# A change to a kernel

A Trainium2 kernel in raw Bass. Each change is traced through the code before it is run; then its result is given, and at the end why.

## The inputs

From the reference program:

~~~python
D_MODEL = 1024
BATCH = 1
SEQ = 256
DEPTH = 2
N_MIXERS = 2
N_LAYERS_A = (DEPTH + 1) // 2
N_LAYERS_B = DEPTH // 2
FOX_HEADS = 16
FOX_HEAD_DIM = D_MODEL // FOX_HEADS
Q_BLOCK = 128
FOX_IN = 4 * D_MODEL + FOX_HEADS
RET_HEADS = 4
RET_QK_DIM = D_MODEL // RET_HEADS
RET_V_DIM = 2 * D_MODEL // RET_HEADS
RET_CHUNK = 128
RET_IN = 2 * RET_HEADS * RET_QK_DIM + 2 * RET_HEADS * RET_V_DIM
N_GROUPS = 4
EXPERTS_PER_GROUP = 8
N_EXPERTS = N_GROUPS * EXPERTS_PER_GROUP
TOP_K = 2
EXPERT_FF = D_MODEL // 2
MOE_BLOCK = 128
EPS = 1e-6
NEG_INF = -1e30
ROPE_BASE = 10000.0
F32 = jnp.float32
CTX_LEN = 256
GRID_W = 64
MLSTM_HEADS = 4
MLSTM_HEAD_DIM = D_MODEL // 8
MLSTM_WIDTH = MLSTM_HEADS * MLSTM_HEAD_DIM
MLSTM_CHUNK = 128
FORGET_BIAS = 4.0
SGU_GROUPS = 4
SGU_WIDTH = D_MODEL // 4
SGU_CHUNK = 128
CONV_WIDTH = D_MODEL // 4
CONV_K = 31
MIX_WIDTH = MLSTM_WIDTH + SGU_WIDTH + CONV_WIDTH
FFN_HIDDEN = int(math.ceil(8 * D_MODEL / 3 / 256)) * 256
Q_OFF = 0
def setup_inputs(seed=0):
    out = dict(first_inputs(seed))
    for name, value in second_inputs(seed + 1).items():
        if name != "x":
            out[name + "_2"] = value
    return out
def setup_inputs(seed=0):
    import zlib
    import numpy as np
    out = dict(_drawn_inputs(seed))
    spreads = {}
    factors = {'ret_gn_gain': 4.829,
     'norm_mix': 3.15,
     'router_group_b': 5.827,
     'router_expert_b': 5.181,
     'norm1_g_2': 5.398,
     'mlstm_g_2': 39.253,
     'sgu_ln_g_2': 8.0,
     'sgu_ln_b_2': 8.0,
     'sgu_b_2': 8.0,
     'conv_b_2': 8.0,
     'conv_ln_g_2': 50.571,
     'conv_ln_b_2': 42.326,
     'norm2_g_2': 6.537,
     'final_g_2': 8.921}
    for name, (base, spread) in spreads.items():
        noise = np.random.default_rng([zlib.crc32(name.encode()), seed]).standard_normal(out[name].shape)
        drawn = base * np.exp(spread * noise) if base else spread * noise
        out[name] = __import__('jax').numpy.asarray(drawn.astype(out[name].dtype))
    for name, factor in factors.items():
        out[name] = (out[name] * factor).astype(out[name].dtype)
    return out
~~~

## The kernel

This version passes the check below. Parts that the changes do not touch are left out, as marked.

~~~python
import contextlib
from contextlib import ExitStack
import numpy as np
import concourse.bass as bass
from concourse import mybir
F32 = mybir.dt.float32
I32 = mybir.dt.int32
F32R = mybir.dt.float32r
ALU = mybir.AluOpType
ACT = mybir.ActivationFunctionType
AX = mybir.AxisListType
MUL, ADD, SUB, MAX, MIN = ALU.mult, ALU.add, ALU.subtract, ALU.max, ALU.min
P = 128
DM = 1024
KC = DM // P
T = 256
EPS = 1e-6
NEG = -1e30
NE = 32
# ... lines 20 to 50 left out
    def up(self, key, by=1):
        self.n += by
        assert not self.final or self.value[key] == self.n, (key, self.n)
        assert self.final or key not in self.value, key
        self.value[key] = self.n
        return self.sem, by
    def at(self, key):
        return self.sem, (self.value[key] if self.final else 1)
class Turns:
    def __init__(self, items, kept):
        self.items, self.at, self.spot, self.past, self.gone = items, 0, {}, {}, {}
        self.now = [None] * len(items)
        self.held = set()
        kept.append(self)
    def rewind(self):
        self.at, self.now = 0, [None] * len(self.items)
    def next(self, key):
        while self.at in self.held:
            self.at = (self.at + 1) % len(self.items)
        i = self.at
        self.at = (i + 1) % len(self.items)
        self.past[key], self.now[i] = self.now[i], key
        self.spot[key] = i
        return self.items[i]
    def __getitem__(self, key):
        return self.items[self.spot.get(key, 0)]
    def hold(self, key):
        self.held.add(self.spot[key])
    def release(self, key):
        self.held.discard(self.spot[key])
    def free(self, key, *events):
        self.gone.setdefault(key, [])
        self.gone[key] += [v for v in events if v not in self.gone[key]]
    def freed(self, key):
        return self.gone.get(self.past[key], [])
# ... lines 86 to 88 left out
    def then_inc(self, *_):
        return self
# ... lines 91 to 97 left out
def bc(ap, shape, *axes):
    for x in axes:
        ap = ap.unsqueeze(x)
    return ap.to_broadcast(shape)
def build(nc, A):
    ctx = ExitStack()
    with ctx:
        kept, sigs, names = [], {}, [0]
        def sig(name):
            if name not in sigs:
                sigs[name] = Sig(ctx.enter_context(nc.semaphore(name)))
            return sigs[name]
# ... lines 110 to 128 left out
        banks = Turns([ctx.enter_context(nc.psum_tensor(f"bank{i}", [P, 512], F32)) for i in range(8)], kept)
# ... lines 130 to 137 left out
        eps, ones, ident = V("eps"), V("ones"), V("ident")
# ... lines 139 to 143 left out
        ev_a, ev_v = sig("gemm_out_act"), sig("gemm_out_dve")
# ... lines 145 to 189 left out
            def free(self, key, *events):
                self.gone[key] = list(events)
# ... lines 192 to 211 left out
            def next(self, key):
                self.group([key])
                return self[key]
# ... lines 215 to 223 left out
            def free(self, key, *events):
                self.gone[key] = list(events)
            def freed(self, key):
                return [v for k in self.past[key] for v in self.gone.get(k, [])]
# ... lines 228 to 246 left out
        class Gemm:
# ... lines 248 to 268 left out
            def out(self, j, o, u):
                return (self.name, j, o, u)
# ... lines 271 to 299 left out
                    dve.tensor_tensor(low.bitcast(F32R), src, high, SUB).then_inc(*lo.up(it["key"]))
# ... lines 301 to 304 left out
            def pe(self, pe):
                for it in self.items:
# ... lines 307 to 328 left out
                    for u in it["outs"]:
# ... lines 330 to 336 left out
                        for k in range(m):
# ... lines 338 to 347 left out
                            for q, (a, b) in enumerate(three):
                                stop = it["end"] and closes and k == m - 1 and q == 2 and jb["bias"] is None
                                done = pe.matmul(out, a.bitcast(F32R), b.bitcast(F32R), start=it["start"] and k == 0 and q == 0 and not halves, stop=stop)
                        if it["end"] and jb["bias"] is not None:
                            done = pe.matmul(out, jb["bias"][1], jb["bias"][0][:, it["o"]:it["o"] + n], start=False, stop=closes)
# ... lines 353 to 360 left out
            def evict(self, e, which, ev, it):
# ... lines 362 to 364 left out
                for u in it["outs"]:
                    key = self.out(it["j"], it["o"], u)
                    ps = self.bk[key][0:min(P, it["n"]), 0:jb["outs"]] if jb["moving"] else self.bk[key][:, 0:it["n"]]
# ... lines 368 to 389 left out
            def act(self, act):
                ahead = len(self.pairs.items)
                for it in self.items:
                    self.act_high(act, it["at"] + ahead)
                    yield it
                    self.evict(act, "a", ev_a, it)
            def dve(self, dve):
                ahead = len(self.pairs.items)
                for it in self.items:
                    self.dve_low(dve, it["at"] + ahead)
                    yield it
                    self.evict(dve, "v", ev_v, it)
        def job(W, K, N, x, outs, xw, moving=True, bias=None, wide=512, fill=None, back=False, **evac):
# ... lines 403 to 408 left out
        class Norm:
# ... lines 410 to 481 left out
            def done(self, c):
# ... lines 483 to 524 left out
            def act(self, act, c):
                events_wait(act, self.ready(c))
                if c >= 2:
                    act.wait_ge(*early_p.at((self.name, c - 2)))
                act.activation(self.scratch[c % 2], self.x[:, c, :], ACT.Square).then_inc(*early_a.up((self.name, c)))
            def pe(self, pe, c):
                if c == 0:
                    banks.held.add(7)
                    banks.next(self.name)
                    banks.held.discard(7)
                    banks.hold(self.name)
                    for s, k in banks.freed(self.name):
                        pe.wait_ge(*s.at(k))
                pe.wait_ge(*early_a.at((self.name, c)))
                s, k = (csum, self.name) if c == KC - 1 else (early_p, (self.name, c))
                pe.matmul(banks[self.name][:, 0:self.n], ones, self.scratch[c % 2], start=c == 0, stop=c == KC - 1).then_inc(*s.up(k))
# ... lines 541 to 545 left out
            def act(self, act, c):
                events_wait(act, self.ready(c))
                act.activation(self.scratch[c], self.x[:, c, :], ACT.Square).then_inc(*early_a.up((self.name, c)))
# ... lines 549 to 566 left out
            def pe(self, pe, c):
                if c < KC - 1:
                    return
                self.turn(pe, 0)
                banks.next(self.name)
                for s, k in banks.freed(self.name):
                    pe.wait_ge(*s.at(k))
                pe.wait_ge(*early_p.at((self.name, c - 1)))
                for a in range(2):
                    for q in (c - 1, c):
                        if q == c:
                            pe.wait_ge(*early_a.at((self.name, c)))
                        n = pe.matmul(banks[self.name][:, a:a + 1], self.scratch[q][:, a * P:(a + 1) * P], ones[:, 0:1], start=q < c, stop=q == c)
                n.then_inc(*csum.up(self.name))
# ... lines 581 to 602 left out
        class Modulation:
# ... lines 604 to 646 left out
            def act(self, act, i):
                if i == 12:
                    return
                key, L = ("mod", self.L, i), self.L
                rr = self.rows.next((L, i))
                act.wait_ge(*mod_mm.at((L, i, 1)))
                if i >= 2:
                    act.wait_ge(*mod_turn.at((L, i - 2)))
                act.activation(rr, banks[key][:, :], ACT.Copy).then_inc(*mod_row.up((L, i)))
                banks.free(key, (mod_row, (L, i)))
# ... lines 657 to 663 left out
            def dve(self, dve, i):
                if not i:
                    return
                L, key = self.L, ("turn", self.L, i - 1)
                if i == 1:
                    dve.wait_ge(*mod_set.at((L, 1)))
                b = bc(V("b_mod", 48 * L + 4 * (i - 1), 4), [P, 4, 2], 2)
                dve.wait_ge(*mod_turn.at((L, i - 1)))
                dve.tensor_tensor(self.mod[:, 4 * (i - 1):4 * i, :], banks[key][:, 0:8].rearrange("p (c v) -> p c v", v=2), b, ADD).then_inc(
                    *mod_out.up((L, i - 1)))
                banks.free(key, (mod_out, (L, i - 1)))
        class FirstNorm(Norm):
            def squares(self, e, which, half):
                for c in (4 * half + which, 4 * half + which + 2):
                    events_wait(e, self.ready(c))
                    if which:
                        e.tensor_tensor(self.sq[:, c, :], self.x[:, c, :], self.x[:, c, :], MUL).then_inc(*sq_v.up((self.name, c)))
                    else:
                        e.activation(self.sq[:, c, :], self.x[:, c, :], ACT.Square).then_inc(*sq_a.up((self.name, c)))
                if which:
                    for c in (4 * half + 1, 4 * half + 3):
                        e.wait_ge(*sq_v.at((self.name, c)))
                        e.wait_ge(*sq_a.at((self.name, c - 1)))
                        e.tensor_tensor(self.sq[:, c, :], self.sq[:, c - 1, :], self.sq[:, c, :], ADD).then_inc(*sq_v.up((self.name, c, "pair")))
# ... lines 688 to 698 left out
        def fox():
# ... lines 700 to 703 left out
            W = A["fox_w_in"][0]
            xt, tmp, rs = room("xt", KC, T), room("tmp", KC, T), room("rs", T)
            qt, kt, gt, v = room("qt", KC, T), room("kt", KC, T), room("gt", KC, T), room("v", 2, DM)
            cum, ncum, wf = room("cum", T), room("ncum", T), room("wf", KC, P)
            cum_s = room("cum_s", T)
            mod = Modulation(0, room)
# ... lines 710 to 721 left out
            X = lambda k: (xh[:, k, :], xl[:, k, :])
# ... lines 723 to 726 left out
            proj = Gemm("fox_in", room, [
# ... lines 728 to 810 left out
            def copy_in(e, i):
# ... lines 812 to 816 left out
                else:
                    e.activation(out, bank, ACT.Copy).then_inc(*x_out_a.up(("in", i)))
# ... lines 819 to 860 left out
            def out_high(act, last):
                if not last:
                    outp.act_high(act, 2)
                act.wait_ge(*av_v.at(N - 1 if last else N - 3))
                for k in chunks(last):
                    act.activation(xh[:, k, :].bitcast(F32R), ot[:, k, :], ACT.Copy).then_inc(*o_h.up(("fox", k)))
            def act(act):
# ... lines 868 to 871 left out
                act.activation(zeros.bitcast(F32R), V("zero"), ACT.Copy).then_inc(*zero_a.up("zeros"))
# ... lines 873 to 881 left out
                act.activation(rows_h.bitcast(F32R), rows, ACT.Copy).then_inc(*row_a.up("high"))
                for it in proj.act(act):
                    if it["at"] == q_end + 1:
                        act.wait_ge(*wf_in.at(64))
                        act.activation(wfh.bitcast(F32R), wf, ACT.Copy).then_inc(*fw_h.up("fox"))
                    if it["at"] == q_end + 4:
# ... lines 888 to 890 left out
                        act.activation(cum, cum, ACT.Ln, bias=ones[:, 0:1]).then_inc(*a_step.up("fox_ln"))
                events_wait(act, in_done)
                mod.setup_act(act)
                for i in range(N + 2):
# ... lines 895 to 901 left out
                    if 1 <= i <= N:
# ... lines 903 to 906 left out
                        act.activation(pt, banks[("turned", i - 1)][:, :], ACT.Copy).then_inc(*wt_a.up(i - 1))
# ... lines 908 to 917 left out
            def dve(dve):
# ... lines 919 to 932 left out
                for it in proj.dve(dve):
# ... lines 934 to 936 left out
                    if it["at"] == q_end + 4:
# ... lines 938 to 945 left out
                        dve.tensor_tensor_scan(cum, bc(ones[:, 0:1], [P, T]), ncum, 0.0, MUL, ADD).then_inc(*cum_v.up("cum"))
# ... lines 947 to 959 left out
                for i in range(N + 2):
                    if 1 <= i <= N:
# ... lines 962 to 966 left out
                        dve.tensor_tensor(s, s, bc(m[:, 4:4 + nh], [P, nh, nk], 2), MUL).then_inc(*sc_w.up(i - 1))
# ... lines 968 to 987 left out
                    if i >= 2:
# ... lines 989 to 991 left out
                        dve.tensor_tensor(ot[q0:q0 + 64, c0:c0 + nh, qb * P:(qb + 1) * P],
                                          banks[("values", i - 2)][q0:q0 + 64, 0:nh * P].rearrange("p (a t) -> p a t", a=nh),
                                          gt[q0:q0 + 64, c0:c0 + nh, qb * P:(qb + 1) * P], MUL).then_inc(*av_v.up(i - 2))
# ... lines 995 to 1010 left out
        def moe(L, before, opened, early_name, x_ready, beside, places, dense, cut):
# ... lines 1012 to 1014 left out
            xt, tmp, rs, xn = room("xt", KC, T), room("tmp", KC, T), room("rs", T), room("xn", 2, DM)
# ... lines 1016 to 1047 left out
                def up(b, k):
                    ring.load(sp, quarter("up", b, k), room, Wu[b, k * 256:(k + 1) * 256, :], 2, DM)
# ... lines 1050 to 1184 left out
            def up_act(act, b, part):
                if part < 3:
                    return
                hs = hs_b.next(K(b))
# ... lines 1189 to 1191 left out
                act.activation(hs[0:64, :], pq[K("up", b)][0:64, 0:256], ACT.Silu).then_inc(*up_a.up(K(b)))
            def up_dve(dve, b, part):
                if part < 3:
                    return
                hs = hs_b[K(b)]
                dve.wait_ge(*up_a.at(K(b)))
                dve.tensor_tensor(hs[0:64, :], hs[0:64, :], pq[K("up", b)][64:128, 0:256], MUL).then_inc(*up_v.up(K(b)))
                pq.free(K("up", b), (up_v, K(b)))
            def across_pe(pe, b):
                key, hs = K("across", b), hs_b[K(b)]
# ... lines 1202 to 1209 left out
            def across_act(act, b):
# ... lines 1211 to 1214 left out
                act.activation(ht, pq[key][:, 0:128].rearrange("p (k h s) -> p k h s", k=2, h=2), ACT.Copy).then_inc(*ac_a.up(K(b)))
# ... lines 1216 to 1258 left out
            def schedule(onehot, prepare, scatter, up, across, down, back, turns, first=0, end=NE + 2):
# ... lines 1260 to 1416 left out
            def act(act):
                events_wait(act, opened)
                norm.root(act)
                for c in range(0, KC, 2):
                    act.activation(xt[:, c, :], x[:, c, :], ACT.Copy, scale=gm[:, c:c + 1]).then_inc(*xg_a.up(K(c)))
                set_table(act, ACT.Exp)
                act.wait_ge(*lg_v.at(K("lg")))
                for i, (a, c) in enumerate(groups):
                    if i == 2:
                        act.wait_ge(*lg_v.at(K("group")))
                        act.activation(gsh, gsh, ACT.Exp).then_inc(*rt_a.up(K("group")))
                        act.wait_ge(*lg_v.at(K("pair")))
                        act.activation(ex, ex, ACT.Exp).then_inc(*rt_a.up(K("pair")))
                    act.wait_ge(*xn_p.at(K(i)))
                    act.activation(xn[:, a, c * P:(c + 4) * P], banks[K("xn", i)][:, :], ACT.Copy, scale=r_tok[:, a:a + 1]).then_inc(
                        *xn_a.up(K(i)))
                    banks.free(K("xn", i), (xn_a, K(i)))
                fs = [none, lambda q, c: prepare_out(act, q, c, True, gath_a), lambda q, b: scatter_out(act, q, b, True, dt_a),
                      lambda b, k: up_act(act, b, k), lambda b: across_act(act, b), none, none]
                turns = side["act"](act)
                run(schedule(*fs, turns, end=cut))
                run(turns)
                rest(act, fs)
            def route(dve):
                n = [0]
                def step(inst):
                    n[0] += 1
                    inst.then_inc(*v_step.up((K("route"), n[0])))
                    return n[0]
# ... lines 1446 to 1451 left out
                dve.tensor_tensor(lg_t[0:36, :], banks[K("logits")][0:36, 0:T], rs[0:36, :], MUL).then_inc(*lg_v.up(K("scaled")))
# ... lines 1453 to 1508 left out
                for a in range(2):
                    step(dve.tensor_tensor(gx[:, a, 0:NE].rearrange("p (g e) -> p g e", g=4), e2[:, 4 * a:4 * a + 4, :],
                                           bc(ohg[:, a], [P, 4, 8], 2), MUL))
# ... lines 1512 to 1522 left out
            def more_blocks(dve):
# ... lines 1524 to 1530 left out
                seq(dve.tensor_tensor_scan(pre, bc(ones[:, 0:1], [P, NE]), nb, 0.0, MUL, ADD))
                yield
                jota = bc(V("jota"), [P, NX, NE], 2)
                seq(dve.tensor_tensor(ohk, bc(pre, [P, NX, NE], 1), jota, ALU.is_gt))
# ... lines 1535 to 1537 left out
                seq(dve.tensor_tensor(ohj, bc(pre, [P, NX, NE], 1), jota, ALU.is_le))
# ... lines 1539 to 1541 left out
                seq(dve.tensor_tensor(ohk, ohj, bc(pre, [P, NX, NE], 1), MUL))
# ... lines 1543 to 1549 left out
                seq(dve.tensor_tensor(ohk, ohj, bc(iota[:, 0:NE], [P, NX, NE], 1), MUL))
# ... lines 1551 to 1559 left out
                for a in range(2):
                    seq(dve.tensor_tensor(ohk, ohj, bc(pos1[:, a], [P, NX, NE], 1), MUL))
# ... lines 1562 to 1566 left out
                    seq(dve.tensor_tensor(ohk, ohj, bc(gx[:, a, 0:NE], [P, NX, NE], 1), MUL))
# ... lines 1568 to 1571 left out
            def dve(dve):
# ... lines 1573 to 1580 left out
                for b in schedule(*fs, beside_each(turns, pieces, 5), end=cut):
# ... lines 1582 to 1596 left out
                                      x[:, 2 * i:2 * i + 2, :], ADD).then_inc(*moe_x.up(K(i)))
                    banks.free(K("acc", i), (moe_x, K(i)))
            room.close()
# ... lines 1600 to 1606 stand in the diff
            gth, gtl = room("gth", 16, T), room("gtl", 16, T)
            xh, xl = gth[:, 0:KC, :], gtl[:, 0:KC, :]
            pairs = pair_buffers(room, 4)
            W = A["ret_w_in"][0]
            tmp, rs = room("tmp", KC, T), room("rs", T)
            qt, kt, v, gt = room("qt", 4, 2, T), room("kt", 4, 2, T), room("v", 2, 2048), room("gt", 16, T)
            qf, kf = qt.rearrange("p h c t -> p (h c) t"), kt.rearrange("p h c t -> p (h c) t")
# ... lines 1614 to 1621 stand in the diff
            dec = dec.rearrange("p (h t) -> p h t", h=4)
            X = lambda k: (xh[:, k, :], xl[:, k, :])
            norm = Norm("ret", x, T, tmp, rs, x_ready)
            norm.split_to(gt[:, 0:KC, :], xh, xl, [(0, T, lambda c: g[:, c:c + 1], None)])
            proj = Gemm("ret_in", room, [
                job(W[:, 0:DM], KC, DM, X, T, norm.done, a=lambda e, j, o, n, ps: e.activation(qf[:, j, :], ps, ACT.Copy)),
# ... lines 1628 to 1634 stand in the diff
                job(A["ret_w_out"][0], 16, DM, lambda k: (gth[:, k, :], gtl[:, k, :]), T, lambda k: [(o_l, ("ret", k // 4))],
                    v=lambda e, j, o, n, ps: e.tensor_tensor(x[:, j, :], ps, x[:, j, :], ADD))], pairs)
            x_done = lambda c: [(ev_v, outp.out(0, 512 * (c // 4), c % 4))]
            early = Early("early1", x, T, [tmp[:, 0, :], tmp[:, 1, :]], x_done)
            in_done = [(ev_a, proj.out(3, 1536, 3)), (rot, ("k", 6))]
            def sp(sp):
                proj.sp(sp)
                for i in range(12):
                    mod.sp(sp, i)
                outp.sp(sp)
# ... lines 1645 to 1662 stand in the diff
            def pe(pe):
                norm.sums(pe)
                run(proj.pe(pe))
                def scores(h):
# ... lines 1667 to 1672 left out
                    for c in range(2):
                        n = pe.matmul(bank[:, T:T + P], kt[:, h, c, P:T], qt[:, h, c, P:T], start=c == 0, stop=c == 1)
                    n.then_inc(*rs_p.up(h))
# ... lines 1676 to 1681 stand in the diff
                        for s, k in banks.freed(key):
                            pe.wait_ge(*s.at(k))
                        for j in range(2):
                            o = h * 512 + (e + j) * P
                            pe.matmul(bank[:, j * T:j * T + P], v[:, 0, o:o + P], s_[:, 0:P], start=True, stop=True)
                            pe.matmul(bank[:, j * T + P:(j + 1) * T], v[:, 0, o:o + P], s_[:, P:T], start=True, stop=False)
# ... lines 1688 to 1708 stand in the diff
                norm.squares(act, 0)
                set_table(act, ACT.Sqrt)
                norm.root(act)
# ... lines 1712 to 1731 stand in the diff
                    act.activation(rs, banks[("var", h)][:, 0:T], ACT.Sqrt, bias=eps, scale=1.0 / 512).then_inc(*rn_a.up(h))
                    banks.free(("var", h), (rn_a, h))
                    act.wait_ge(*rn_v.at(h))
# ... lines 1735 to 1741 stand in the diff
                norm.squares(dve, 1)
                norm.rstd(dve)
                norm.split_dve(dve, {2: lambda: proj.dve_low(dve, 1), 4: lambda: proj.dve_low(dve, 2)})
                cosb, sinb = bc(cos, [P, 4, T], 1), bc(sin, [P, 4, T], 1)
                dve.wait_ge(*tab_in.at("tab"))
                def rotate(m, name):
                    seq = in_order(dve, rot, name)
                    a, b = m[:, :, 0, :], m[:, :, 1, :]
                    seq(dve.tensor_tensor(t4[:, 0], a, sinb, MUL))
                    seq(dve.tensor_tensor(t4[:, 1], b, sinb, MUL))
                    seq(dve.tensor_tensor(a, a, cosb, MUL))
# ... lines 1753 to 1759 stand in the diff
                            rotate(m, name)
                def scores(h):
                    s_, bank = sts.next(h), banks[("rsc", h)]
                    dve.wait_ge(*rs_p.at(h))
                    for s, k in sts.freed(h):
                        dve.wait_ge(*s.at(k))
# ... lines 1766 to 1795 stand in the diff
            return room, early.name, x_done, dict(sp=sp, pe=pe, act=act, dve=dve, pool=pool)
        gr_p, gr_a, gate_v, gate_a = sig("gate_row_mm"), sig("gate_row"), sig("gate_step"), sig("gate_act")
# ... lines 1798 to 1806 left out
        def take(pe, bk, key, whole=False):
# ... lines 1808 to 1811 left out
        def residual(L, g0, v):
            mod = mods[:, 128 * L:128 * L + 96].rearrange("p (c v) -> p c v", v=2)
            def ev(e, j, o, n, ps):
                z = xr[:, j, v * T:(v + 1) * T]
                return e.scalar_tensor_tensor(z, ps, mod[:, g0 + j, v:v + 1], z, MUL, ADD)
            return ev
        def gains(L, i, sh, v):
            mod = mods[:, 128 * L:128 * L + 96].rearrange("p (c v) -> p c v", v=2)
            gm = mods[:, 128 * L + 96:128 * L + 128].rearrange("p (i c v) -> p i c v", i=2, c=8)
            return [(0, T, lambda c: gm[:, i, c, v:v + 1], lambda c: mod[:, sh + c, v:v + 1])]
# ... lines 1822 to 1828 left out
        def mixer(L, v, get, part, room, bk, opened, npairs, wide, rate, deep, early_in=None, x_ready=None, xx=None, rs=None):
# ... lines 1830 to 1832 left out
            xs, cn, last = xr[:, :, v * T:(v + 1) * T], states[L], last_m[:, L:L + 1]
            xx = get("xx", KC, 2, T) if xx is None else xx
            xh, xl = xx[:, :, 0, :], xx[:, :, 1, :]
            yt, rs, tm = get("yt", KC, T), get("rs", T) if rs is None else rs, get("tm", KC, T)
# ... lines 1837 to 1858 left out
            qs_t, st_t, ks_t, wb_t = None, None, Turns(kss, kept), Turns(wbs, kept)
            if not states_only:
# ... lines 1861 to 1873 left out
                qs_t, st_t = Turns(qss, kept), Turns(sts, kept)
            emt, ut_ = rs[:, 0:16], rs[:, 32:48]
            W = A["w_in_2"][L]
            X = lambda k: (xh[:, k, :], xl[:, k, :])
            XN = lambda k, a: (xh[:, k, a * P:(a + 1) * P], xl[:, k, a * P:(a + 1) * P])
            bcv, bu, bq, bk_ = V("bc", 4 * L, 4), V("bu", 2 * L, 2), V("bq", 4 * L, 4), V("bk", 4 * L, 4)
# ... lines 1880 to 1882 left out
            else:
                norm = Norm(early_in or name, xs, T, yt, rs, x_ready or (lambda c: []), early=bool(early_in), bk=bk)
                norm.split_to(tm, xh, xl, gains(L, 0, 0, v))
            def biased(d, f, b):
                return lambda e, j, o, n, ps: e.activation(d[:, j, :], ps, f, bias=b[:, j:j + 1])
# ... lines 1888 to 1899 left out
            jobs = dict(
                gate=lambda: job(W[:, 2048:2064], KC, 16, X, T, norm.done, wide=256, fill=xx[:, 0],
# ... lines 1902 to 1913 left out
            proj = Gemm(f"{name}_in", room, [jobs[n]() for n in where], pairs, opened=opened, bk=bk)
# ... lines 1915 to 1949 left out
            def gate_rows_pe(pe):
                pe.wait_ge(*ev_a.at(proj.out(0, 0, 0)))
# ... lines 1952 to 1955 left out
            def conv_sum_pe(pe, which):
                bank = take(pe, bk, K("ln", which))
                pe.wait_ge(*(ln_a.at(K("sq")) if which else conv_v.at(conv_end)))
# ... lines 1959 to 2095 left out
            def gate_rows_act(act):
                for j in range(2):
                    act.wait_ge(*gr_p.at(K(j)))
                    act.activation((g_f if j else g_in)[0:8, :], bk[K("row", j)][0:8, 0:T], ACT.Copy).then_inc(*gr_a.up(K(j)))
                    bk.free(K("row", j), (gr_a, K(j)))
            def gate_logs_act(act):
# ... lines 2102 to 2105 left out
                act.activation(B, B, ACT.Ln, bias=ones[0:8, 0:1]).then_inc(*gate_a.up(K("ln")))
            def conv_ln_act(act, which):
                if not which:
                    act.wait_ge(*ln_v.at(K("centred")))
                    act.activation(cva, cvg, ACT.Square).then_inc(*ln_a.up(K("sq")))
                    return
                act.wait_ge(*ln_p.at(K(1)))
                act.activation(rs, bk[K("ln", 1)][:, 0:T], ACT.Sqrt, bias=eps, scale=1.0 / 256).then_inc(*ln_a.up(K("root")))
# ... lines 2114 to 2137 left out
            def act(act):
# ... lines 2139 to 2155 left out
                act.activation(nw.rearrange("p a c t -> p (a c) t").bitcast(F32R), bc(V("mask_z"), [P, 4, P], 1), ACT.Copy).then_inc(
# ... lines 2157 to 2162 left out
                act.activation(bks, bk_, ACT.Copy, scale=128 ** -0.5).then_inc(*bks_a.up(K()))
# ... lines 2164 to 2185 left out
                act.activation(g_f[0:8, :], rU[0:8, ::-1], ACT.Copy).then_inc(*gate_a.up(K("turned")))
                for a in range(2):
                    act.wait_ge(*kn_p.at(K(a)))
                    act.activation(kn[:, a], bk[K("kn", a)][:, :].rearrange("p (h d) -> p h d", h=4), ACT.Copy).then_inc(*kn_a.up(K(a)))
                    bk.free(K("kn", a), (kn_a, K(a)))
                    if not states_only:
                        for k in (4 + 2 * a, 5 + 2 * a):
                            act.activation(xh[:, k, :].bitcast(F32R), yt[:, k, :], ACT.Copy).then_inc(*o_h.up((name, k)))
                    yield
                for d in range(2):
# ... lines 2196 to 2198 left out
                    act.activation(ut_[:, 8 * d:8 * d + 8], bank[:, 8:16], ACT.Copy).then_inc(*gt_a.up(K(d, "u")))
# ... lines 2200 to 2218 left out
                act.activation(sq4[0], hn[:, 0, :].rearrange("p (h d) -> p h d", h=4), ACT.Square).then_inc(*hs_a.up(K(0)))
# ... lines 2220 to 2225 left out
                for a in range(2):
                    act.wait_ge(*yt_p.at(K(a)))
                    for h in range(4):
                        act.activation(yt[:, h, a * P:(a + 1) * P], bk[K("yt", a)][:, h * P:(h + 1) * P], ACT.Copy, scale=mg[:, h:h + 1]).then_inc(
# ... lines 2230 to 2233 left out
                for k in range(4):
                    act.activation(xh[:, k, :].bitcast(F32R), yt[:, k, :], ACT.Copy).then_inc(*o_h.up((name, k)))
# ... lines 2236 to 2240 left out
            def gate_chain(dve):
                def step(inst):
                    n[0] += 1
                    inst.then_inc(*gate_v.up(K(n[0])))
# ... lines 2245 to 2284 left out
                dve.tensor_copy(last[0:8, :], prev).then_inc(*lastm_v.up(K()))
# ... lines 2286 to 2289 left out
            def conv(dve):
# ... lines 2291 to 2294 left out
                dve.wait_ge(*ev_a.at(proj.out(at_["conv_g"], 0, 1)))
# ... lines 2296 to 2341 left out
            def conv_ln_dve(dve, which):
                ct, ps = cvg, bk[K("ln", which)][:, 0:T]
                if not which:
# ... lines 2345 to 2347 left out
                    n.then_inc(*ln_v.up(K("centred")))
# ... lines 2349 to 2351 left out
                dve.reciprocal(rs, rs).then_inc(*ln_v.up(K("rstd")))
                dve.wait_ge(*ln_v.at(K("rstd")))
                dve.tensor_tensor(ct, ct, bc(rs, [P, 2, T], 1), MUL).then_inc(*ln_v.up(K("scaled")))
            def sgu_dve(dve, step, cs=()):
                if step == 0:
                    dve.wait_ge(*ev_a.at(proj.out(at_["sgu_v"], 0, 1)))
# ... lines 2358 to 2363 left out
                if step == 1:
# ... lines 2365 to 2372 left out
                    dve.tensor_tensor(sv, sv, bc(lngb[:, 0, :], [P, 2, 256], 1), MUL).then_inc(*sgu_v.up(K("gain")))
                    dve.wait_ge(*sgu_v.at(K("gain")))
                    dve.tensor_tensor(sv, sv, bc(lngb[:, 1, :], [P, 2, 256], 1), ADD).then_inc(*sgu_v.up(K("shift")))
# ... lines 2376 to 2381 left out
            def decay_dve(dve, i, hp):
# ... lines 2383 to 2385 left out
                dve.tensor_tensor(dts[i % 2][:, 2 * hp:2 * hp + 2, :], bv[:, :, 0, :], bc(masks[d], [P, 2, P], 1), ADD).then_inc(*pl_v.up(K(i, hp)))
                bk.free(K("decay", i, hp), (pl_v, K(i, hp)))
            def prelude_dve(dve, i):
# ... lines 2389 to 2403 left out
                if i not in final:
# ... lines 2405 to 2410 left out
                    dve.tensor_tensor(ks, kn[:, a], bc(dt[:, :, le], [P, 4, P], 2), MUL).then_inc(*ks_v.up(K(i)))
# ... lines 2412 to 2450 left out
            def dve(dve):
# ... lines 2452 to 2528 left out
                for a in (1, 0):
                    h4 = hn[:, a, :].rearrange("p (h d) -> p h d", h=4)
                    if a:
                        dve.tensor_tensor(sq4[a], h4, h4, MUL).then_inc(*hs_v.up(K(a, "sq")))
                        dve.wait_ge(*hs_v.at(K(a, "sq")))
# ... lines 2534 to 2559 left out
        def ffn(L, v, room, lane, bk, opened, pairs, wide, x_ready, early_in=None, rs=None):
# ... lines 2561 to 2565 left out
            rs = room("rs", T) if rs is None else rs
            sg = Turns([room("sg", T) for _ in range(2)], kept)
            st, get = room.part()
            sq, tm = get("sq", KC, T), get("tm", KC, T)
# ... lines 2570 to 2577 left out
            X = lambda k: (xh[:, k, :], xl[:, k, :])
# ... lines 2579 to 2584 left out
            def up_out(e, c, ps):
                s = sg[K(c)]
                e.wait_ge(*ev_a.at(up.out(2 * (c // 2), 0, c % 2)))
# ... lines 2588 to 2609 left out
            def pe(pe):
                norm.sums(pe)
                yield
                yield
                if not v:
                    yield
                    yield from norm_turns(lambda part: None)
                for _ in up.pe(pe):
                    yield
                if early:
                    out_proj_pe(pe, down, early)
                else:
                    yield from down.pe(pe)
            def hidden_parts(e, it, which):
                if not it["end"] or it["j"] % 2 == 0:
                    return
                for u in range(2):
# ... lines 2627 to 2632 left out
                    else:
                        e.wait_ge(*ev_v.at(up.out(it["j"], 0, u)))
                        e.activation(hh[:, c, :].bitcast(F32R), s, ACT.Copy).then_inc(*ff_h.up(K(c)))
            def act(act):
                events_wait(act, opened)
                norm.squares(act, 0)
                yield
                if v:
                    up.act_high(act, 1)
                norm.root(act)
                if v:
                    up.act_high(act, 2)
                    norm.split_act(act)
                else:
                    yield
                    yield from norm_turns(lambda part: norm.split_act(act, part))
                yield
                for it in up.act_paced(act):
                    if it is None:
                        yield
                        continue
                    hidden_parts(act, it, 0)
                    yield
                if early:
                    out_proj_act(act, down, early)
                else:
                    yield from down.act_paced(act)
            def dve(dve):
                events_wait(dve, opened)
                norm.squares(dve, 1)
                if v:
                    up.dve_low(dve, 1)
                yield
                dve.wait_ge(*gm_v.at(L))
                norm.rstd(dve)
                if v:
                    norm.split_dve(dve, {4: lambda: up.dve_low(dve, 2)})
                else:
                    yield
                    yield from norm_turns(lambda part: norm.split_dve(dve, None, part))
                yield
                for it in up.dve_paced(dve):
                    if it is None:
                        yield
                        continue
                    hidden_parts(dve, it, 1)
                    yield
                if early:
                    run(down.dve(dve))
                else:
                    yield from down.dve_paced(dve)
# ... lines 2684 to 2734 left out
            def pe(pe):
                for i in range(1, 4):
                    early.turn(pe, i)
            def act(act):
                events_wait(act, opened)
                act.wait_ge(*csum.at(early.name))
                act.activation(rt, banks[early.name][:, 0:2], ACT.Sqrt, bias=eps, scale=1.0 / DM).then_inc(*root.up(early.name))
                act.wait_ge(*rstd.at(early.name))
                for i in (0, 2):
                    a, c = groups[i]
                    act.wait_ge(*tr_x.at(("out", i)))
                    act.activation(res[:, a, c * P:(c + 4) * P], banks[("out", i)][:, :], ACT.Identity, scale=rt[:, a:a + 1]).then_inc(
                        *x_out_a.up(("out", i)))
            def dve(dve):
                events_wait(dve, opened)
                dve.wait_ge(*root.at(early.name))
                dve.reciprocal(rt, rt).then_inc(*rstd.up(early.name))
                dve.wait_ge(*rstd.at(early.name))
                for i in (1, 3):
                    a, c = groups[i]
                    dve.wait_ge(*tr_x.at(("out", i)))
                    dve.tensor_scalar(res[:, a, c * P:(c + 4) * P], banks[("out", i)][:, :], rt[:, a:a + 1], None, MUL).then_inc(
                        *x_out.up(("out", i)))
# ... lines 2758 to 2762 left out
        room, early, x_done, s = fox()
        stages.append(s)
        room, x_done, s = moe(0, room, ended(x_done, early), early, x_done, context_mixer,
                              (("up", 1), ("up", 3), "across", ("down", 0)), (), NE - 2)
        stages.append(s)
        room, early, x_done, s = ret(room, x_done(0), x_done)
        stages.append(s)
        room, x_done, s = moe(1, room, ended(x_done, early), early, x_done, context_ffn,
                              (("up", 0), ("up", 1), ("up", 2), ("up", 3), "across", ("down", 0)), (("down", 1),), NE)
# ... lines 2772 to 2903 left out
~~~

## The check

Each version is built for the chip and then run in the instruction-level simulator with its race detector on. The run must end, and the outputs must be finite and agree with the reference within bounds. A version can fail by a data race, a semaphore race, a deadlock, NaN or inf, wrong values, a read of memory that it has not written, or a refusal by the build. The simulator fills memory that was never written with NaN and refuses most reads of bytes that still belong to an earlier tile.

## Change 1, to the kernel above

~~~diff
--- before.py
+++ after.py
@@ -1600,7 +1600,7 @@
             done = lambda c: [(moe_x, K(c // 2))]
             return room, done, dict(sp=sp, pe=pe, act=act, dve=dve, pool=pool)
         rot, rs_p, rs_v, rv_p, rv_a = sig("rotated"), sig("ret_score"), sig("ret_decayed"), sig("ret_value"), sig("ret_value_out")
-        rc_p, rc_v, rc_a, rn_p, rn_a, rn_v = sig("mean_mm"), sig("centred"), sig("centred_sq"), sig("var_mm"), sig("var_root"), sig("ret_gated")
+        vc_v, rv_v, rn_p, rn_a, rn_v = sig("value_centred"), sig("value_gated_ret"), sig("var_mm"), sig("var_root"), sig("ret_gated")
         tab_in = sig("ret_tab_in")
         def ret(before, opened, x_ready):
             room = Room("ret", 4, before, opened)
@@ -1614,8 +1614,8 @@
             t4 = tmp.rearrange("p (a h) t -> p a h t", a=2)
             sts = Turns([room("st", 384) for _ in range(2)], kept)
             mod = Modulation(1, room)
-            o_b = Turns([tmp[:, 0:4, :], room("o", 4, T)], kept)
-            sq = tmp[:, 4:8, :]
+            sq_b = Turns([tmp[:, 0:4, :], tmp[:, 4:8, :]], kept)
+            v_sum = room("v_sum", 4, 2)
             gn, g = V("gn"), V("norm_mix", 8, 8)
             tab = room("tab", 1536)
             cos, sin, dec = (tab[:, o:o + w] for o, w in RET_TAB.values())
@@ -1628,7 +1628,8 @@
                 job(W[:, DM:2 * DM], KC, DM, X, T, norm.done,
                     a=lambda e, j, o, n, ps: e.activation(kf[:, j, :], ps, ACT.Copy, scale=1.0 / 16)),
                 job(W[:, 2 * DM:4 * DM], KC, 2048, lambda k, a: (xh[:, k, a * P:(a + 1) * P], xl[:, k, a * P:(a + 1) * P]), (0, 1),
-                    norm.done, moving=False, a=lambda e, a, o, n, ps: e.activation(v[:, a, o:o + n], ps, ACT.Copy)),
+                    norm.done, moving=False,
+                    a=lambda e, a, o, n, ps: e.activation(v[:, a, o:o + n], ps, ACT.Copy, accum_out=v_sum[:, o // 512, a:a + 1])),
                 job(W[:, 4 * DM:6 * DM], KC, 2048, X, T, norm.done,
                     a=lambda e, j, o, n, ps: e.activation(gt[:, j, :], ps, ACT.Silu))], pairs)
             outp = Gemm("ret_out", room, [
@@ -1645,18 +1646,17 @@
             def pool(pool):
                 events_wait(pool, opened)
                 pool.dma_start(tab, A["ret_tab"]).then_inc(*tab_in.up("tab", 16))
-            def schedule(scores, values, centre, norm_, step):
+            def schedule(scores, values, gate, norm_, step):
                 scores(0)
                 values(0)
-                at = 0
                 for h in range(4):
                     if h < 3:
                         scores(h + 1)
-                    centre(h)
+                    gate(h)
                     step(3 * h)
-                    step(3 * h + 1)
                     if h < 3:
                         values(h + 1)
+                    step(3 * h + 1)
                     norm_(h)
                     step(3 * h + 2)
                 step(12)
@@ -1676,6 +1676,7 @@
                 def values(h):
                     s_ = sts[h]
                     pe.wait_ge(*rs_v.at(h))
+                    pe.wait_ge(*vc_v.at(h))
                     for e in range(0, 4, 2):
                         key = ("rv", h, e)
                         bank = banks.next(key)
@@ -1688,21 +1689,18 @@
                             n = pe.matmul(bank[:, j * T + P:(j + 1) * T], v[:, 1, o:o + P], s_[:, T:T + P], start=False, stop=True)
                         n.then_inc(*rv_p.up((h, e)))
                     sts.free(h, (rv_p, (h, 2)))
-                def column_sum(key, views):
+                def var(h):
+                    key, sq = ("var", h), sq_b[h]
                     bank = banks.next(key)
                     for s, k in banks.freed(key):
                         pe.wait_ge(*s.at(k))
-                    for i, w in enumerate(views):
-                        n = pe.matmul(bank[:, 0:T], ones, w, start=i == 0, stop=i == len(views) - 1)
-                    return n
-                def centre(h):
                     pe.wait_ge(*rv_a.at((h, 2)))
-                    column_sum(("mean", h), [o_b[h][:, e, :] for e in range(4)]).then_inc(*rc_p.up(h))
-                def var(h):
-                    pe.wait_ge(*rc_a.at(h))
-                    column_sum(("var", h), [sq[:, e, :] for e in range(4)]).then_inc(*rn_p.up(h))
+                    for i in range(4):
+                        n = pe.matmul(bank[:, 0:T], ones, sq[:, i, :], start=i == 0, stop=i == 3)
+                    n.then_inc(*rn_p.up(h))
+                    sq_b.free(h, (rn_p, h))
                 events_wait(pe, in_done)
-                schedule(scores, values, centre, var, lambda i: mod.pe(pe, i))
+                schedule(scores, values, lambda h: None, var, lambda i: mod.pe(pe, i))
                 out_proj_pe(pe, outp, early)
             def act(act):
                 events_wait(act, opened)
@@ -1712,20 +1710,14 @@
                 proj.act_high(act, 2)
                 norm.split_act(act)
                 run(proj.act(act))
-                def values(h):
-                    o_ = o_b.next(h)
-                    for s, k in o_b.freed(h):
+                def gate(h):
+                    sq = sq_b.next(h)
+                    for s, k in sq_b.freed(h):
                         act.wait_ge(*s.at(k))
                     for e in range(0, 4, 2):
                         act.wait_ge(*rv_p.at((h, e)))
-                        act.activation(o_[:, e:e + 2, :], banks[("rv", h, e)][:, :].rearrange("p (a t) -> p a t", a=2), ACT.Copy).then_inc(
+                        act.activation(sq[:, e:e + 2, :], banks[("rv", h, e)][:, :].rearrange("p (a t) -> p a t", a=2), ACT.Square).then_inc(
                             *rv_a.up((h, e)))
-                        banks.free(("rv", h, e), (rv_a, (h, e)))
-                def centre(h):
-                    act.wait_ge(*rc_v.at(h))
-                    if h:
-                        act.wait_ge(*rn_p.at(h - 1))
-                    act.activation(sq, o_b[h], ACT.Square).then_inc(*rc_a.up(h))
                 def var(h):
                     hs = slice(4 * h, 4 * h + 4)
                     act.wait_ge(*rn_p.at(h))
@@ -1735,7 +1727,7 @@
                     act.activation(gth[:, hs, :].bitcast(F32R), gt[:, hs, :], ACT.Copy).then_inc(*o_h.up(("ret", h)))
                 events_wait(act, in_done)
                 mod.setup_act(act)
-                schedule(lambda h: None, values, centre, var, lambda i: mod.act(act, i))
+                schedule(lambda h: None, lambda h: None, gate, var, lambda i: mod.act(act, i))
                 out_proj_act(act, outp, early)
             def dve(dve):
                 events_wait(dve, opened)
@@ -1753,7 +1745,18 @@
                     seq(dve.tensor_tensor(b, b, cosb, MUL))
                     seq(dve.tensor_tensor(a, a, t4[:, 1], SUB))
                     seq(dve.tensor_tensor(b, b, t4[:, 0], ADD))
+                def centre(h):
+                    dve.wait_ge(*ev_a.at(proj.out(2, 512 * h, 1)))
+                    dve.tensor_scalar(v_sum[:, h, :], v_sum[:, h, :], -1.0 / 512, None, MUL).then_inc(*vc_v.up((h, "mean")))
+                    dve.wait_ge(*vc_v.at((h, "mean")))
+                    for a in range(2):
+                        z = v[:, a, 512 * h:512 * h + 512]
+                        n = dve.tensor_scalar(z, z, v_sum[:, h, a:a + 1], None, ADD)
+                    n.then_inc(*vc_v.up(h))
                 for it in proj.dve(dve):
+                    for h in range(4):
+                        if it["at"] == proj.last[2, 512 * h] + 1:
+                            centre(h)
                     for j, m, name in ((0, qt, "q"), (1, kt, "k")):
                         if it["at"] == proj.last[j, 512] + 1:
                             dve.wait_ge(*ev_a.at(proj.out(j, 512, 3)))
@@ -1766,30 +1769,26 @@
                     dve.tensor_tensor(s_[:, 0:T], bank[:, 0:T], dec[:, h, :], MUL)
                     dve.tensor_tensor(s_[:, T:T + P], bank[:, T:T + P], dec[:, h, 0:P], MUL).then_inc(*rs_v.up(h))
                     banks.free(("rsc", h), (rs_v, h))
-                def centre(h):
-                    o_, ps = o_b[h], banks[("mean", h)][:, 0:T]
-                    dve.wait_ge(*rc_p.at(h))
-                    for e in range(4):
-                        n = dve.scalar_tensor_tensor(o_[:, e, :], ps, -1.0 / 512, o_[:, e, :], MUL, ADD)
-                    n.then_inc(*rc_v.up(h))
-                    banks.free(("mean", h), (rc_v, h))
+                def gate(h):
+                    for e in range(0, 4, 2):
+                        dve.wait_ge(*rv_a.at((h, e)))
+                        for j in range(2):
+                            c = 4 * h + e + j
+                            n = dve.scalar_tensor_tensor(gt[:, c, :], banks[("rv", h, e)][:, j * T:(j + 1) * T], gn[:, c:c + 1], gt[:, c, :], MUL, MUL)
+                        n.then_inc(*rv_v.up((h, e)))
+                        banks.free(("rv", h, e), (rv_v, (h, e)))
                 def var(h):
-                    o_ = o_b[h]
                     hs = slice(4 * h, 4 * h + 4)
                     seq = in_order(dve, v_step, ("ret", h))
                     dve.wait_ge(*rn_a.at(h))
                     seq(dve.reciprocal(rs, rs))
-                    seq(dve.tensor_tensor(o_, o_, bc(rs, [P, 4, T], 1), MUL))
-                    for e in range(4):
-                        j = 4 * h + e
-                        n = dve.scalar_tensor_tensor(gt[:, j, :], o_[:, e, :], gn[:, j:j + 1], gt[:, j, :], MUL, MUL)
-                    n.then_inc(*rn_v.up(h))
-                    o_b.free(h, (rn_v, h))
+                    dve.wait_ge(*rv_v.at((h, 2)))
+                    dve.tensor_tensor(gt[:, hs, :], gt[:, hs, :], bc(rs, [P, 4, T], 1), MUL).then_inc(*rn_v.up(h))
                     dve.wait_ge(*o_h.at(("ret", h)))
                     dve.tensor_tensor(gtl[:, hs, :].bitcast(F32R), gt[:, hs, :], gth[:, hs, :], SUB).then_inc(*o_l.up(("ret", h)))
                 events_wait(dve, in_done)
                 mod.setup_dve(dve)
-                schedule(scores, lambda h: None, centre, var, lambda i: mod.dve(dve, i))
+                schedule(scores, lambda h: None, gate, var, lambda i: mod.dve(dve, i))
                 mod.gains_dve(dve)
                 run(outp.dve(dve))
             room.close()
~~~

### Trace

1. Hunks in order.
   - Signals: `rc_p, rc_v, rc_a` go, `vc_v` and `rv_v` come.
   - Buffers: `o_b` and `sq` go (and with them room "o", 4 KiB per partition). `sq_b` has two slots, `tmp[:, 0:4, :]` and `tmp[:, 4:8, :]`. `v_sum` is [P,4,2], 32 bytes per partition.
   - Value job: the eviction gains `accum_out`.
   - Schedule: `centre` becomes `gate`, and `values(h + 1)` moves between `step(3h)` and `step(3h+1)`.
   - PE: `values` gains a wait on `vc_v`. The mean matmul goes. `var` waits on `rv_a` and frees `sq_b`.
   - ACT: squares the "rv" banks straight from PSUM.
   - DVE: `centre` on `v` runs inside the projection loop. `gate` reads "rv". `var` scales `gt` by `rs`.

2. Is the arithmetic still group normalisation? An output is o[e,t] = sum over s of v[s,e]·st[s,t]. Its mean over the 512 channels equals the same sum with v's row mean, so subtracting the row mean from `v[:, a, 512h:512h+512]` centres o. `v_sum` is scaled by -1/512 and added, then squares are summed by `ones` and `scale=1.0 / 512` gives the variance. The gate forms (ps·gn)·gt, and `var` multiplies by 1/root. The product has the same factors as before, so the values agree.

3. Who writes `v_sum` before its first read? The eviction writes `v_sum[:, o // 512, a:a + 1]`. The default `wide=512` and N=2048 give o = 0, 512, 1024, 1536, so indices 0..3, and a is 0 or 1. All eight columns are written, each a [P,1] fp32 SBUF operand. The Trainium skill lists an accumulator output for ACTIVATE, summing fp32 results along the free dim. `Copy` leaves the value itself, so the sum is that of v. How the builder attaches the increment when an accumulator is present is not printed.

4. Is `centre(h)` ordered after those writes? It waits `ev_a.at(proj.out(2, 512 * h, 1))`, the second row block's eviction. The first block is earlier on ACT, a strict FIFO engine, and the count covers both. The scaling signals `(h, "mean")` and DVE waits for that before reading the scalar, which closes the same-engine hazard. Two adds follow in place, and the last signals `vc_v` at h. The values are 1, 2 for h=0 and 7, 8 for h=3, all increments from DVE in program order.

5. Could `centre` block the projection? It runs at item `last[2, 512h] + 1`. The wait needs ACT's eviction of item `last`, for which PE needs high and low parts up to `last`. DVE issued those parts four items earlier through `it["at"] + ahead`. ACT reaches that eviction after `act_high(last + 4)`, which needs nothing from DVE beyond work already issued. For h=3 the next item exists because job 3 follows. The existing rotation uses the same placement, and the dependency runs backwards only, so there is no cycle.

6. Can PE read uncentred `v`? `values(h)` has `pe.wait_ge(*vc_v.at(h))` ahead of every matmul, and both blocks are covered by the last add's increment. No other reader of `v` is printed.

7. Are two engines on one "rv" bank at once? ACT squares bank (h,0) and signals `rv_a`. DVE `gate` waits `rv_a.at((h, e))` before reading that bank. While DVE reads (h,0), ACT may read (h,2), a different 2 KiB bank. The bank is freed by `rv_v` after both DVE reads, and these follow ACT's read. A PE reuse waits on that through `banks.freed`, so the collision suspicion fails.

8. The later release of "rv" banks could deadlock. Taking mod then turn in each step, the rotation, relative to a start bank, is:
   - rsc0 b0, rv0 b1 b2, rsc1 b3, mod0 b4, rv1 b5 b6.
   - mod1 b7, turn0 b0, var0 b1, mod2 b2, turn1 b3.
   - rsc2 b4, mod3 b5, turn2 b6, rv2 b7 b0.

   var0 needs rv(0,0) freed by DVE `gate(0)`, which precedes DVE step 0. mod3 and turn2 need `gate(1)`, which DVE runs after `scores(2)`, already issued by PE, and before step 3. ACT's `gate(1)` precedes its step 3 too. In the middle, mod6 and turn5 need `gate(2)`, with `scores(3)` already issued. At the end turn8 and mod10 need `gate(3)`, which comes before step 9 on ACT and DVE. `mod.pe`'s own order is left out; exchanging mod and turn keeps these needs on earlier work.

9. Is there a cycle through the moved `values`? PE `values(h+1)` waits `rs_v.at(h+1)`. DVE `scores(h+1)` runs at the start of iteration h, before `gate(h)`, so nothing later is needed. PE `var(0)` then waits `rv_a.at((0, 2))`, given by ACT before its step 0. ACT step 1 waits for `mod_mm` of index 1, which PE issues after `values(1)`. This is also clear.

10. Slots of `sq_b`: h = 0, 1, 2, 3 take 0, 1, 0, 1. ACT `gate(2)` waits `freed(2)`, which is `rn_p` at 0, the PE reads done. `gate(3)` waits `rn_p` at 1. The first write into `tmp` follows `events_wait(act, in_done)`, whose `(rot, ("k", 6))` is the sixth, last printed rotation step, so `t4` is finished. The early norm's scratch `tmp[:, 0, :]` and `tmp[:, 1, :]` are written by ACT after `rn_p` at 3, which follows var(2) on PE.

11. Removed waits: DVE's `rc_p` guarded the mean bank, which is gone; ACT's `rc_v` and `rn_p.at(h - 1)` guarded the old single `sq`, now replaced by slots. `rs` is overwritten for h+1 only after ACT waited `rn_v.at(h)`, DVE's last read of `rs`. DVE's reciprocal goes through `seq`, whose body is left out; its old use before a dependent read fits a wait after the instruction. `rv_v.at((h, 2))` orders the gate's writes of `gt` before the product, and `rn_v` orders that product before ACT's high copy.

12. Operand legality: the gate has one PSUM tensor, one SBUF tensor and a [P,1] scalar, within the skill's limit of one PSUM tensor input for VectorE. The Square reads PSUM and writes SBUF fp32. Space falls by about 4 KiB. Whether other stages use the dropped names is not in the printed lines.

13. Weighing: no fault was found. The riskiest access is DVE reading the "rv" bank that ACT also reads, closed by `dve.wait_ge(*rv_a.at((h, e)))`, with release by `rv_v`. The remaining doubt is the accumulator output's signalling. The forecast is that the version will pass.

Verdict before the run: it passes the check (chance of passing: 85 in 100).

### Result

The version passed the check. It also gave the right result on a Trainium2 chip.

## Why change 1 passed

A near version failed with a data race:

~~~text
PsumBankConflict: PSUM bank conflict (core 0): DVE READ(bank7) and the earlier Activation READ(bank7) both use PSUM bank 7, partitions 0-31, and nothing orders them: the earlier instruction is Activation instruction #498 and engine DVE is only synchronized with Activation instructions through #495.
Prior Instruction I-21829 : ACT Activation wait:S[ret_value]>=1 out=[dt.float32@tmp_132_set:[[2048, 128], [1, 512]]] in=[dt.float32@bank7_set:[[512, 128], [1, 512]], 0, 1, 0] func=ActivationFunctionType.Square  update:S[ret_value_out]++1
[cut]
~~~

From that version to this one:

~~~diff
--- before.py
+++ after.py
@@ -1719,5 +1719,4 @@
                         act.activation(sq[:, e:e + 2, :], banks[("rv", h, e)][:, :].rearrange("p (a t) -> p a t", a=2), ACT.Square).then_inc(
                             *rv_a.up((h, e)))
-                        banks.free(("rv", h, e), (rv_a, (h, e)))
                 def var(h):
                     hs = slice(4 * h, 4 * h + 4)
@@ -1773,5 +1772,5 @@
                 def gate(h):
                     for e in range(0, 4, 2):
-                        dve.wait_ge(*rv_p.at((h, e)))
+                        dve.wait_ge(*rv_a.at((h, e)))
                         for j in range(2):
                             c = 4 * h + e + j
~~~

The place most open to failure is the new double reading of each "rv" bank. ACT squares it straight from PSUM, and DVE's `gate` multiplies `gt` by the same bank. `dve.wait_ge(*rv_a.at((h, e)))` holds DVE until the Square of that bank has completed. The release through `rv_v` comes after DVE's reads, so PE cannot rewrite the bank early.

The near version waited on `rv_p.at((h, e))`, the PE event that ACT waits on too, so both readers could start together. Its message shows this: the ACT Square on bank7 waits `S[ret_value]>=1` and updates `S[ret_value_out]`, while DVE is synchronized with Activation only through #495 and the Square is #498. The DVE instruction is not printed; it is likely the first `scalar_tensor_tensor` of `gate(0)`.

The deciding rule is the Trainium skill's PSUM page: two engines on one bank and quadrant at once collide, a ScalarE read with a VectorE read included. The message says the same. In the kernel before the change only ACT read these banks in the printed lines, copying them to `o_b`. The near version on a chip: not run.

The trace in hindsight. The forecast was right. One clause of step 11 is incomplete: `rc_v` did not only guard the old single `sq`. It also held ACT's Square until DVE had centred `o_b[h]`, and that wait goes because `v` is now centred first. The other steps hold in the printed lines. Step 7 decided it: it found ACT and DVE on one "rv" bank and closed that with `rv_a`, the very wait that the near version lacked. Its remark that (h,0) and (h,2) are different banks also holds, since each key takes its own turn.

Step 8's bank walk recounts correctly under its one-bank-each reading of mod and turn, but `mod.pe` is left out. Step 5 rests on the unprinted bodies of `act_high` and `dve_low`, step 10 on the unprinted end of the ACT stream, and step 11 on the unprinted `in_order`.

The pass, with the right result on the chip, settles the doubt in steps 3 and 13 about signalling with `accum_out`.

To carry over. When a change lets a second engine read a PSUM bank that another engine already reads, check that one reader waits on the other's completion and not merely on the matmul that both consume, and that the bank is released after the later reader.
